# Hybrid mLSTM and differential attention block with squared-ReLU feed-forward and gate

A Trainium2 kernel in Tile, and a series of changes to it. Each change is traced through the code, then its result is given.

The first phase walks `ORDER`, projecting 512-token tiles for differential attention and for the mLSTM, and runs those two as generators between the projection matmuls. Each fp32 operand of the weight products is split into a rounded float32r part and its remainder, and three matmuls per product accumulate in PSUM. Weight groups pass through rings cut from `wbuf`, with one group loaded ahead by `next_w`, and some split groups are kept in the DRAM tile `wsd` and reloaded from there. The second phase handles two halves of 1024 tokens: output projection with residual (already done by `first_out` for the first 512 tokens), squared-ReLU feed-forward, and a tanh-based gate. Buffers are shared by hand-made rings over a few large tiles, and the tracked reads and writes of those bytes order the engines and the DMA transfers.

## The inputs

The reference program's inputs, by name, type and shape:

~~~text
x: float32 [1, 2048, 1024]
p: float32 [1, 1, 2048, 256]
attn_norm_g: float32 [1, 1024]
w_in: float32 [1, 1024, 3592]
conv_w: float32 [1, 4, 1024]
conv_b: float32 [1, 1024]
igate_b: float32 [1, 4]
fgate_b: float32 [1, 4]
mlstm_norm_g: float32 [1, 512]
q_norm_g: float32 [1, 64]
k_norm_g: float32 [1, 64]
lambda_q1: float32 [1, 64]
lambda_k1: float32 [1, 64]
lambda_q2: float32 [1, 64]
lambda_k2: float32 [1, 64]
attn_sub_norm_g: float32 [1, 512]
w_out: float32 [1, 1024, 1024]
mlp_norm_g: float32 [1, 1024]
w_up: float32 [1, 1024, 4096]
w_down: float32 [1, 4096, 1024]
ple_norm_g: float32 [1, 1024]
w_ple_gate: float32 [1, 1024, 1024]
w_ple_proj: float32 [1, 256, 1024]
~~~

## The kernel

This version passes the check below. Parts that the changes do not touch are left out, as marked.

~~~python
from contextlib import ExitStack
import concourse.bass as bass
import concourse.tile as tile
from concourse import mybir
from concourse._compat import with_exitstack
F32 = mybir.dt.float32
F32R = mybir.dt.float32r
BF16 = mybir.dt.bfloat16
AF = mybir.ActivationFunctionType
ALU = mybir.AluOpType
AX = mybir.AxisListType
PSUM = bass.MemoryType.PSUM
DRAM = bass.MemoryType.DRAM
P = 128
D = 1024
S = 2048
KT = D // P
NH = 4
FF = 4096
EPS = 1e-6
T1 = 512
NT1 = S // T1
T2 = 1024
NT2 = S // T2
LAM_INIT = 0.8 - 0.6
QSC = 128.0 ** -0.5
NW, NR, NKT, LEAD = 8, 2, 4, 4
PACE = 0.85
KSD = 1
NKS = 2
FY = 1.2
AHEAD = 1
MOVES = [(("z", "s"), ("z", "ta")), (), (("ta", "s"),), (("z", "s"),)]
ORDER = [("a", 0), ("a", 1), ("a", 2), ("m", 0), ("m", 1), ("a", 3), ("m", 2), ("m", 3)]
@with_exitstack
def hybrid_block(ctx: ExitStack, tc: tile.TileContext, a: dict, out: bass.AP):
    nc = tc.nc
    const = ctx.enter_context(tc.tile_pool(name="const", bufs=1))
    dram = ctx.enter_context(tc.tile_pool(name="dram", bufs=1, space=DRAM))
    shared = ctx.enter_context(tc.tile_pool(name="shared", bufs=1))
    banks = Banks(ctx.enter_context(tc.tile_pool(name="banks", bufs=1, space=PSUM)))
    yT = [dram.tile([D, T2], F32, name=f"yT_d{i}") for i in range(NT2)]
    hd = dram.tile([D, T1], F32, name="h_d")
    qkdr = dram.tile([NH, NT1, P, 4, T1], F32, name="qk_d")
    vdr = dram.tile([NH // 2, NT1, P, 4, 2 * P], F32, name="v_d")
    wsd = dram.tile([14, KT // 2, P, 4, 264], F32, name="ws_d")
    wbuf = shared.tile([P, 2 * NW * 528], F32R, name="wbuf")
    ubuf = shared.tile([P, 16 * T1], F32R, name="ubuf")
    ybuf = shared.tile([P, 3 * 1024], F32R, name="ybuf")
    pre = shared.tile([P, T1], F32, name="pre")
    acc0 = shared.tile([P, T1], F32, name="acc0")
    rbuf = shared.tile([P, max(4096, 3072 + NR * 528)], F32, name="rbuf")
    ident = const.tile([P, P], F32, name="ident")
    identr = const.tile([P, P], F32R, name="identr")
    identb = const.tile([P, P], BF16, name="identb")
    masks = const.tile([P, 2, P], BF16, name="masksb")
    ones = const.tile([P, P], F32, name="ones")
    nc.vector.memset(ones, 1.0)
    negh = const.tile([P, 1], F32, name="negh")
    g23 = const.tile([P, 3, KT], F32, name="g23")
    nc.vector.memset(negh, -0.5)
    warm = const.tile([P, 1], F32, name="warm")
    nc.scalar.activation(warm, negh, AF.Copy)
    def split(raw, hi, lo, eng=nc.gpsimd):
        nc.scalar.activation(hi, raw, AF.Copy)
        eng.tensor_tensor(out=lo, in0=raw, in1=hi.bitcast(F32), op=ALU.subtract)
    nb = T1 // P
    def rstd_col(sq, pc, v):
        for b in range(nb):
            nc.tensor.matmul(pc[:, b:b + 1], lhsT=sq[:, b * P:(b + 1) * P], rhs=ones[:, 0:1], start=True, stop=True)
        nc.vector.tensor_scalar(out=v, in0=pc[:, 0:nb], scalar1=1.0 / D, scalar2=EPS, op0=ALU.mult, op1=ALU.add)
        nc.gpsimd.tensor_tensor(out=v, in0=v, in1=negh.broadcast_to([P, nb]), op=ALU.pow)
    def spread(v, pb, out_t):
        for b in range(nb):
            nc.vector.tensor_scalar(out=out_t[:, b * P:(b + 1) * P], in0=ident, scalar1=v[:, b:b + 1], scalar2=None,
                                    op0=ALU.mult)
        nc.tensor.matmul(pb, lhsT=ones, rhs=out_t, start=True, stop=True)
        nc.vector.tensor_copy(out_t, pb)
    phase1(tc, a, wbuf, ubuf, rbuf, banks, yT, hd, qkdr, vdr, wsd, ident, identr, identb, masks, ones, negh, split, rstd_col, spread, acc0)
    phase2(tc, a, wbuf, ubuf, rbuf, ybuf, pre, acc0, g23, banks, yT, hd, out, split, rstd_col, spread)
def cut(buf, base, *dims, cast=None):
    n = 1
    for d in dims:
        n *= d
    t = buf[:, base:base + n]
    if cast:
        t = t.bitcast(cast)
    if len(dims) == 2:
        t = t.rearrange("p (a b) -> p a b", a=dims[0])
    elif len(dims) == 3:
        t = t.rearrange("p (a b c) -> p a b c", a=dims[0], b=dims[1])
    return t
class Ring:
    def __init__(self, pool):
        self.pool = pool
        self.sets = {}
    def put(self, tag, tiles):
        self.sets[tag] = [tiles, 0]
    def tile(self, shape, dtype, tag=None, name=None, bufs=1):
        tag = tag or name
        if tag not in self.sets:
            b = self.pool.tile([shape[0], bufs] + list(shape[1:]), dtype, name=f"{tag}_r")
            self.put(tag, [b[:, i] for i in range(bufs)])
        e = self.sets[tag]
        t = e[0][e[1] % len(e[0])]
        e[1] += 1
        return t
def mm3(nc, ps, pairs, start=True, stop=True):
    n = len(pairs)
    for i, (lh, ll, rh, rl) in enumerate(pairs):
        nc.tensor.matmul(ps, lhsT=lh, rhs=rh, start=(start and i == 0), stop=False)
        nc.tensor.matmul(ps, lhsT=lh, rhs=rl, start=False, stop=False)
        nc.tensor.matmul(ps, lhsT=ll, rhs=rh, start=False, stop=(stop and i == n - 1))
class Banks:
    def __init__(self, pool):
        self.b = [pool.tile([P, T1], F32, name=f"bank{i}") for i in range(8)]
    def deal(self, **n):
        self.rings, self.at = {}, {}
        i = 0
        for k, c in n.items():
            self.rings[k] = self.b[i:i + c]
            self.at[k] = 0
            i += c
        assert i <= 8
    def move(self, src, dst):
        r = self.rings[src]
        k = self.at[src] % len(r)
        b = r[k]
        self.rings[src] = r[k + 1:] + r[:k]
        self.at[src] = 0
        d = self.rings[dst]
        k = self.at[dst] % len(d)
        self.rings[dst] = d[k:] + [b] + d[:k]
        self.at[dst] = 0
    def tile(self, shape, dtype, tag):
        r = self.rings[tag]
        t = r[self.at[tag] % len(r)]
        self.at[tag] += 1
        return cut(t[0:shape[0]], 0, *shape[1:], cast=None if dtype == F32 else dtype)
def phase1(tc, a, wbuf, ubuf, rbuf, ps, yT, hd, qkdr, vdr, wsd, ident, identr, identb, masks, ones, negh, split, rstd_col, spread, acc0):
    nc = tc.nc
    with ExitStack() as ctx:
        pool = lambda name, bufs=1, **k: ctx.enter_context(tc.tile_pool(name=name, bufs=bufs, **k))
        pa = Ring(pool("p1a"))
        pu = Ring(pool("p1u"))
        st = Ring(pool("p1s"))
        pm = Ring(pool("p1m"))
        pc = pool("p1c")
        pw = Ring(None)
        pw.put("ws", [cut(wbuf, i * 1056, 2, 2, 264) for i in range(NW)])
        pu.put("xk", [cut(rbuf, i * 1024, KT, P) for i in range(2)])
        pu.put("sq", [cut(rbuf, 2048, KT, P)])
        pw.put("wraw", [cut(rbuf, 3072 + i * 528, 2, 264) for i in range(NR)])
        gcol = pc.tile([P, KT], F32, name="gcol")
        nc.sync.dma_start(gcol, a["attn_g"])
        cw = pc.tile([P, 8, 4], F32, name="cw")
        cb = pc.tile([P, 8], F32, name="cb")
        gb = pc.tile([P, 8], F32, name="gb")
        small = pc.tile([P, 16], F32, name="small")
        mg, sg, le, nlam, mrow = small[:, 0:4], small[:, 4:8], small[:, 8:10], small[:, 10:11], small[0:1, 11:15]
        qkg = pc.tile([P, 2, 64], F32, name="qkg")
        rope = pc.tile([P, 16, 2, 16], F32, name="rope")
        def constants():
# ... lines 164 to 170 left out
            nc.vector.tensor_scalar(out=cb, in0=cb, scalar1=0.5, scalar2=None, op0=ALU.mult)
            nc.sync.dma_start(gb, a["gate_b"].broadcast_to([P, 8]))
            nc.sync.dma_start(mg, a["mlstm_g"])
            nc.vector.tensor_scalar(out=mg, in0=mg, scalar1=0.5, scalar2=None, op0=ALU.mult)
            nc.sync.dma_start(sg, a["sub_g"])
            nc.vector.tensor_scalar(out=sg, in0=sg, scalar1=1.0 - LAM_INIT, scalar2=None, op0=ALU.mult)
            nc.sync.dma_start(qkg, a["qk_g"].broadcast_to([P, 2, 64]))
            nc.vector.tensor_scalar(out=qkg, in0=qkg, scalar1=8.0, scalar2=None, op0=ALU.mult)
            nc.sync.dma_start(rope, a["rope"])
            mtmp = pa.tile([P, 2 * P], F32, tag="vs", name="vs", bufs=2).rearrange("p (a b) -> p a b", a=2)
            nc.sync.dma_start(mtmp, a["masks"])
            nc.vector.tensor_copy(masks, mtmp)
            lv = pa.tile([P, 2 * P], F32, tag="vs", name="vs", bufs=2).rearrange("p (a b) -> p a b", a=4)
            nc.sync.dma_start(lv, a["lam"].broadcast_to([P, 4, 64]))
            nc.vector.tensor_tensor(out=lv[:, 0:4:2], in0=lv[:, 0:4:2], in1=lv[:, 1:4:2], op=ALU.mult)
            nc.vector.tensor_reduce(out=le, in_=lv[:, 0:4:2], op=ALU.add, axis=AX.X)
            nc.scalar.activation(le, le, AF.Exp)
            nc.vector.tensor_tensor(out=nlam, in0=le[:, 1:2], in1=le[:, 0:1], op=ALU.subtract)
            nc.vector.tensor_scalar(out=nlam, in0=nlam, scalar1=LAM_INIT, scalar2=None, op0=ALU.subtract)
        sel = pc.tile([P, 16], F32R, name="sel")
        tail = pc.tile([P, 8, 3], F32, name="tail")
        nc.vector.memset(tail, 0.0)
        nc.vector.memset(mrow, 0.0)
        C1 = [pc.tile([P, 129], F32, name=f"C1_{h}") for h in range(NH)]
        w_in = a["w_in"]
        Uh = cut(ubuf, 0, 4, KT, P)
        Ul = cut(ubuf, 4096, 4, KT, P)
        gB = gcol.unsqueeze(2).broadcast_to([P, KT, P])
        pl = lambda t: t.rearrange("p a b -> p (a b)")
        kept, late_st = set(), []
        flat4 = lambda t: t.bitcast(F32).rearrange("p a b c -> p (a b) c")
        def store_w(lag):
            while len(late_st) > lag:
                ws, g, k, n = late_st.pop(0)
                nc.sync.dma_start(wsd[g, k // 2, :, :, :n], flat4(ws)[:, :, :n])
        def load_w(g, width, keep, first=False):
            r = []
            for k in range(0, KT, 2):
                ws = pw.tile([P, 2, 2, 264], F32R, tag="ws")
                hi, lo = ws[:, 0, :, :width], ws[:, 1, :, :width]
                if g in kept:
                    store_w(0)
                    nc.sync.dma_start(flat4(ws)[:, :, :width], wsd[g, k // 2, :, :, :width])
                    r += [(hi[:, i], lo[:, i]) for i in range(2)]
                    continue
                raw = pw.tile([P, 2, 264], F32, tag="wraw")[:, :, :width]
                nc.sync.dma_start(raw, w_in[g, :, k:k + 2, :width])
                if first and k % 4 == 0:
                    nc.vector.tensor_copy(hi, raw)
                    nc.vector.tensor_tensor(out=lo, in0=raw, in1=hi.bitcast(F32), op=ALU.subtract)
                else:
                    split(raw, hi, lo)
                r += [(hi[:, i], lo[:, i]) for i in range(2)]
                if keep:
                    late_st.append((ws, g, k, width))
                store_w(2)
            if keep:
                kept.add(g)
            return r
        wseq, wq = [], []
        for kind, j in ORDER:
            if kind == "a":
                wseq += [(8 + g, 256 if g else 264, j == (0 if g >= 3 else 1)) for g in range(6)]
            else:
                wseq += [(g, 256, j == 0) for g in (0, 1, 2, 3, 4, 5, 7, 6)]
        def next_w():
            while wseq and len(wq) < 1 + AHEAD:
                wq.append(load_w(*wseq.pop(0)))
            return wq.pop(0)
        def u_front(j, tb):
            if rcol[j] is None:
                rcol[j] = pc.tile([P, 2, 4], F32, name=f"rcol{j}")
                stats.add(j)
            xk = pu.tile([P, KT, P], F32, tag="xk", name="xk")
            start = j == 0 and tb == 0 and j in stats
            if start:
                for k in range(KT):
# ... lines 248 to 257 left out
            if j in stats:
                sq = pu.tile([P, KT, P], F32, tag="sq", name="sq", bufs=1)
                acc = pu.tile([P, P], F32, tag="acc", name="acc", bufs=2)
# ... lines 261 to 269 left out
        def u_back(j, tb, xk, acc):
            if xk is not None:
                split(xk, Uh[:, tb], Ul[:, tb], nc.gpsimd if j and tb % 2 else nc.vector)
            if acc is not None:
                r = rcol[j]
                c = r[:, 0, tb:tb + 1]
                pr = ps.tile([P, 1], F32, "m")
                nc.tensor.matmul(pr, lhsT=acc, rhs=ones[:, 0:1], start=True, stop=True)
                nc.vector.tensor_scalar(out=c, in0=pr, scalar1=1.0 / D, scalar2=EPS, op0=ALU.mult, op1=ALU.add)
                nc.gpsimd.tensor_tensor(out=c, in0=c, in1=negh, op=ALU.pow)
                nc.vector.tensor_scalar(out=r[:, 1, tb:tb + 1], in0=c, scalar1=0.5, scalar2=None, op0=ALU.mult)
        def make_u(j, fronts):
            for tb in range(4):
                u_back(j, tb, *(fronts.pop(0) if fronts else u_front(j, tb)))
            stats.discard(j)
# ... lines 285 to 287 left out
        def step_m(n=1):
            while n and todo:
                try:
                    next(todo[0])
                    n -= 1
                except StopIteration:
                    todo.pop(0)
        def flush_m():
            while todo:
                step_m()
        def nat(W, tb, n, z):
            prs = [(Uh[:, tb, k], Ul[:, tb, k], W[k][0][:, :n], W[k][1][:, :n]) for k in range(KT)]
            for q in range(2):
                mm3(nc, z[:, :n], prs[4 * q:4 * q + 4], q == 0, q == 1)
                step_m(1)
                yield 1.4
        def trn(W, m, z):
            b = slice(m * P, (m + 1) * P)
            prs = [(W[k][0][:, b], W[k][1][:, b], Uh[:, :, k], Ul[:, :, k]) for k in range(KT)]
            for q in range(4):
                mm3(nc, z.rearrange("p (a b) -> p a b", a=4), prs[2 * q:2 * q + 2], q == 0, q == 3)
                step_m(1)
                yield 1.4
        cols = [[] for _ in range(NT1)]
        def z_attn(j, ahead):
            late = []
            for g in range(6):
# ... lines 315 to 317 left out
                W = next_w()
                if g == 0:
                    G = pm.tile([P, 2, NH, 4], F32, tag="G", name="G", bufs=1)
                for tb in range(4):
                    z = ps.tile([P, T1], F32, "z")
# ... lines 323 to 328 left out
                    if g % 3 == 0:
                        vs = pa.tile([P, 2 * P], F32, tag="vs", name="vs", bufs=2)
                        nc.scalar.activation(vs, z[:, 0:256], AF.Copy, scale=r)
                        nc.sync.dma_start(vdr[g // 3, j, :, tb], vs)
                    else:
                        h = 2 * (g // 3) + g % 3 - 1
                        KS = qk_prep(nc, pa, st, 4 * j + tb, z, r, qkg, rope, negh, j < KSD)
# ... lines 336 to 342 left out
        def z_mlstm(j, ahead):
            rrow = pu.tile([P, T1], F32, tag="row", name="row", bufs=1)
            spread(rcol[j][:, 0], ps.tile([P, T1], F32, "m"), rrow)
            for h in range(NH):
                V1 = pm.tile([P, 4, 129], F32, tag="V1", name="V1", bufs=2)
                og = pm.tile([P, 4, P], F32, tag="og", name="og", bufs=2)
                qk = []
                def vo():
                    W = next_w()
                    for tb in range(4):
                        z = ps.tile([P, T1], F32, "z")
                        yield from nat(W, tb, 256, z)
                        nc.scalar.activation(V1[:, tb, 0:128], z[:, 0:128], AF.Copy, scale=rcol[j][:, 0, tb:tb + 1])
                        nc.scalar.activation(og[:, tb], z[:, 128:256], AF.Tanh, scale=rcol[j][:, 1, tb:tb + 1])
                    nc.vector.memset(V1[:, :, 128:129], 1.0)
                def qkt():
                    W = next_w()
                    for m in range(2):
                        z = ps.tile([P, T1], F32, "z")
                        yield from trn(W, m, z)
                        blk = 4 * m + h
                        zc = pm.tile([P, 3 + T1], F32, tag="zc", name="zc", bufs=2)
# ... lines 365 to 367 left out
                        cv = pm.tile([P, T1], F32, tag="cv", name="cv", bufs=1)
# ... lines 369 to 374 left out
                        th = pm.tile([P, T1], F32, tag="qT" if m == 0 else "kT", name="qkT", bufs=1)
# ... lines 376 to 386 left out
        def attention():
            KK, VV, YO, Q, F, B = {}, {}, {}, {}, {}, {}
            n = len(units)
            def load_q(u):
                j, h, tb = units[u]
                qt = pa.tile([P, 2, 2, 2 * P], F32R, tag="QT", name="QT", bufs=2)
                for e in range(2):
                    for d in range(2):
                        nc.sync.dma_start(qt[d * 64:(d + 1) * 64, e].bitcast(F32),
                                          qkdr[h, j, e * 64:(e + 1) * 64, 0:2, tb * P:(tb + 2) * P])
                Q[u] = Q[u + 1] = qt
            for u in range(n + 2):
                fg, bg = iter(()), iter(())
                v = u
                if v < n:
# ... lines 402 to 412 left out
                    if tb == 0:
                        KK[h] = []
                        for jj in range(j + 1):
                            kt = pa.tile([P, 2, T1], F32R, tag="KT", name="kt", bufs=NKT)
# ... lines 417 to 422 left out
                if 0 <= v < n:
                    j, h, tb = units[v]
                    if tb == 0:
                        VV[h] = []
                        for jj in range(j + 1):
                            vt = pa.tile([P, 4, P], F32, tag="V", name="vt", bufs=4)
# ... lines 429 to 438 left out
                while live:
# ... lines 440 to 444 left out
                    if first:
                        first = False
                        v = u - 2
                        if 0 <= v < n:
                            j, h, tb = units[v]
                            if tb == 0:
                                YO[h] = pa.tile([P, T1], F32, tag="yo", name="yo", bufs=1)
                            py = ps.tile([P, P], F32, "ta")
# ... lines 453 to 456 left out
        def first_out():
# ... lines 458 to 462 left out
            def load(m):
                raw = pw.tile([P, KT, P], F32, tag="oraw")
                hi = pw.tile([P, KT, P], F32R, tag="ohi")
                lo = pw.tile([P, KT, P], F32R, tag="olo")
                nc.sync.dma_start(raw, a["w_out"][m])
                split(raw, hi, lo)
                return hi, lo
            Y = []
            for k in range(KT):
                raw = pu.tile([P, T1], F32, tag="yraw")
# ... lines 473 to 478 left out
            W = [load(0), load(1)]
            for m in range(KT):
                hi, lo = W.pop(0)
                hm = pu.tile([P, T1], F32, tag="hm")
                nc.sync.dma_start(hm, a["xT"][m * P:(m + 1) * P, 0:T1])
                z = ps.tile([P, T1], F32, "z")
                for q in range(4):
                    mm3(nc, z, [(hi[:, k], lo[:, k], Y[k][:, 0], Y[k][:, 1]) for k in (2 * q, 2 * q + 1)], q == 0, q == 3)
                    step_m(1)
                    yield 1.4
                nc.vector.tensor_tensor(out=hm, in0=z, in1=hm, op=ALU.add)
                sq = pu.tile([P, T1], F32, tag="yraw") if m else acc0
                nc.scalar.activation(sq, hm, AF.Square)
                if m:
                    nc.gpsimd.tensor_tensor(out=acc0, in0=acc0, in1=sq, op=ALU.add)
                nc.sync.dma_start(hd[m * P:(m + 1) * P], hm)
                if m + 2 < KT:
                    W.append(load(m + 2))
        def project():
            fronts = []
            for i, (kind, j) in enumerate(ORDER):
                if i == 0 or j != ORDER[i - 1][1]:
                    make_u(j, fronts)
                def ahead():
                    if i + 1 < len(ORDER) and ORDER[i + 1][1] != j:
                        fronts.extend(u_front(ORDER[i + 1][1], tb) for tb in range(2))
                yield from (z_mlstm if kind == "m" else z_attn)(j, ahead)
                if kind == "a":
                    done.add(j)
            yield from first_out()
# ... lines 509 to 539 left out
def gates(tc, nc, pm, ps, G, mrow, ident, ones, cols):
    g = lambda shape, nm: pm.tile(shape, F32, tag="g_" + nm, name="g_" + nm, bufs=1)
# ... lines 542 to 550 left out
    pt = ps.tile([P, 2, P], F32, "m")
# ... lines 552 to 560 left out
    p2 = ps.tile([1, 2, NH, 4], F32, "m")
# ... lines 562 to 574 left out
    p3 = ps.tile([16, 2], F32, "m")
# ... lines 576 to 579 left out
    X = q[:, 3]
# ... lines 581 to 584 left out
    X2 = pm.tile([P, P], F32R, tag="g_X", name="g_X", bufs=3)
# ... lines 586 to 596 left out
    p4 = ps.tile([P, 5, 16], F32, "m")
# ... lines 598 to 600 left out
    ct = pm.tile([P, 5, 16], F32, tag="g_ct", name="g_ct", bufs=3)
# ... lines 602 to 604 left out
def mlstm(tc, nc, pm, ps, st, j, h, qT, kT, V1, og, cols, C1, mg, sel, ident, identb, masks, negh, yT):
    X, ct = cols
    N1 = pm.tile([P, 4, 129], F32, tag="N1", name="N1", bufs=1)
    ss = st.tile([P, 4], F32, tag="mss", name="mss", bufs=4)
    for c in range(4):
# ... lines 610 to 612 left out
        p1 = ps.tile([P, 3, P], F32, "m")
# ... lines 614 to 617 left out
        Dm = pm.tile([P, P], F32, tag="Dm", name="Dm", bufs=2)
        nc.scalar.activation(Dm, p1[:, 0], AF.Exp, bias=ct[:, 0, r:r + 1])
        nc.vector.scalar_tensor_tensor(out=Dm, in0=p1[:, 1], scalar=QSC, in1=Dm, op0=ALU.mult, op1=ALU.mult)
        kw = pm.tile([P, P], F32, tag="kw", name="kw", bufs=2)
# ... lines 622 to 624 left out
        p2 = ps.tile([P, 3, 129], F32, "m")
# ... lines 626 to 632 left out
        else:
            I1 = pm.tile([P, 129], F32, tag="I1", name="I1", bufs=1)
# ... lines 635 to 637 left out
        scr = pm.tile([P, P], BF16, tag="scr", name="scr", bufs=1)
        nc.scalar.activation(scr, N1[:, c, 0:128], AF.Square, accum_out=ss[:, c:c + 1])
        yield
    dd = st.tile([P, 4], F32, tag="mdd", name="mdd", bufs=4)
# ... lines 642 to 654 left out
    py = ps.tile([P, 4, P], F32, "m")
    for c in range(4):
        nc.tensor.transpose(py[:, c], og[:, c], ident)
    yo = pm.tile([P, T1], F32, tag="yo", name="yo", bufs=1)
    nc.scalar.activation(yo, py.rearrange("p a b -> p (a b)"), AF.Copy, scale=mg)
    nc.sync.dma_start(yT[j // 2][h * P:(h + 1) * P, (j % 2) * T1:(j % 2 + 1) * T1], yo)
    yield
def qk_prep(nc, pa, st, i, z, r, qkg, rope, negh, on_dve):
    flat = lambda t: t.rearrange("p a b -> p (a b)")
    qn = pa.tile([P, 4, 64], F32, tag="qn", name="qn", bufs=3)
    nc.scalar.activation(flat(qn), z[:, 0:256], AF.Copy, scale=r)
    fresh = "qscr" not in pa.sets
    scr = pa.tile([P, 4, 65], F32, tag="qscr", name="qscr", bufs=1)
    if fresh:
        nc.vector.memset(scr[:, :, 64:65], 64.0 * EPS)
    rn = st.tile([P, 4], F32, tag="rn", name="rn", bufs=4)
    nc.scalar.activation(scr[:, :, 0:64], z[:, 0:256].rearrange("p (a b) -> p a b", a=4), AF.Square, scale=r)
    nc.vector.tensor_reduce(out=rn, in_=scr, op=ALU.add, axis=AX.X)
    nc.gpsimd.tensor_tensor(out=rn, in0=rn, in1=negh.broadcast_to([P, 4]), op=ALU.pow)
    for e in range(4):
        nc.vector.scalar_tensor_tensor(out=qn[:, e], in0=qn[:, e], scalar=rn[:, e:e + 1], in1=qkg[:, e // 2],
                                       op0=ALU.mult, op1=ALU.mult)
    cc = rope[:, i, 0].unsqueeze(1)
    ssn = rope[:, i, 1].unsqueeze(1)
    t1 = pa.tile([P, 4, 16], F32, tag="t1", name="t1", bufs=2)
    t2 = pa.tile([P, 4, 16], F32, tag="t2", name="t2", bufs=2)
    nc.vector.tensor_tensor(out=t1, in0=qn[:, :, 0:16], in1=cc.broadcast_to([P, 4, 16]), op=ALU.mult)
    nc.vector.tensor_tensor(out=t2[:, :, 0:8], in0=qn[:, :, 8:16], in1=ssn[:, :, 0:8].broadcast_to([P, 4, 8]), op=ALU.mult)
    nc.vector.tensor_tensor(out=t2[:, :, 8:16], in0=qn[:, :, 0:8], in1=ssn[:, :, 8:16].broadcast_to([P, 4, 8]), op=ALU.mult)
    nc.vector.tensor_tensor(out=qn[:, :, 0:16], in0=t1, in1=t2, op=ALU.add)
    KS = pa.tile([P, 4, 2, 64], F32R, tag="KS", name="KS", bufs=NKS)
    if on_dve:
# ... lines 687 to 691 left out
def k_out(nc, pa, ps, identr, KS, dst, on_dve):
    pk = ps.tile([P, 4, P], F32R, "m")
    for m in range(4):
        nc.tensor.transpose(pk[:, m], KS[:, m].rearrange("p a b -> p (a b)"), identr)
    ks = pa.tile([P, 4, P], F32R, tag="kst", name="kst", bufs=2)
    if on_dve:
        nc.vector.tensor_copy(ks, pk.bitcast(F32))
    else:
        nc.scalar.activation(ks, pk.bitcast(F32), AF.Copy)
    nc.sync.dma_start(dst, ks.bitcast(F32))
def attn_front(nc, pa, ps, st, i, QT, KK, nlam, identb, masks, out):
# ... lines 703 to 710 left out
    PP = []
    lp = st.tile([P, 2, 4], F32, tag="lp", name="lp", bufs=3)
    mxp = st.tile([P, 2, 4], F32, tag="mxp", name="mxp", bufs=3)
    mx = st.tile([P, 2], F32, tag="mx", name="mx", bufs=3)
    for m in range(2):
        row, sps = [], []
        for ci, (c0, n) in enumerate(chunks):
            Sp = ps.tile([P, T1], F32, "s")
# ... lines 719 to 729 left out
        for ci, (c0, n) in enumerate(chunks):
            pp = pa.tile([P, T1], F32, tag=f"PP{m}", name="pp", bufs=4 * (2 - m))
# ... lines 732 to 736 left out
    ll = st.tile([P, 2], F32, tag="ll", name="ll", bufs=4)
    nc.vector.tensor_reduce(out=ll, in_=lp[:, :, 0:nch], op=ALU.add, axis=AX.X)
    sc = st.tile([P, 2], F32, tag="sc", name="sc", bufs=3)
    nc.vector.reciprocal(sc[:, 0:1], ll[:, 1:2])
    nc.vector.scalar_tensor_tensor(out=sc[:, 0:1], in0=ll[:, 0:1], scalar=nlam, in1=sc[:, 0:1], op0=ALU.mult, op1=ALU.mult)
    for ci, (c0, n) in enumerate(chunks):
        A = PP[0][ci]
# ... lines 744 to 746 left out
def attn_back(nc, pa, ps, st, i, h, front, VV, ident, negh, out):
    chunks, PP, ll = front
    ats = []
    for ci, (c0, n) in enumerate(chunks):
        A = PP[ci]
        pt = ps.tile([P, T1], F32, "ta")
        for b in range(n // P):
            nc.tensor.transpose(pt[:, b * P:(b + 1) * P], A[:, b * P:(b + 1) * P], ident)
        at = pa.tile([P, T1], F32, tag="at", name="at", bufs=4)
# ... lines 756 to 761 left out
    po = ps.tile([P, P], F32, "ta")
# ... lines 763 to 767 left out
    y = pa.tile([P, P], F32, tag="ya", name="ya", bufs=2)
    nc.scalar.activation(y, po, AF.Copy)
    ss = st.tile([P, 2], F32, tag="ass", name="ass", bufs=3)
    scr = pa.tile([P, P], BF16, tag="ascr", name="ascr", bufs=1)
    nc.scalar.activation(scr, y, AF.Square, accum_out=ss[:, 0:1])
    nc.vector.scalar_tensor_tensor(out=ss[:, 1:2], in0=ll[:, 0:1], scalar=EPS, in1=ll[:, 0:1], op0=ALU.mult, op1=ALU.mult)
    nc.vector.scalar_tensor_tensor(out=ss[:, 0:1], in0=ss[:, 0:1], scalar=1.0 / P, in1=ss[:, 1:2], op0=ALU.mult, op1=ALU.add)
    nc.gpsimd.tensor_tensor(out=ss[:, 0:1], in0=ss[:, 0:1], in1=negh, op=ALU.pow)
    nc.vector.tensor_scalar(out=y, in0=y, scalar1=ss[:, 0:1], scalar2=None, op0=ALU.mult)
    out.append(y)
    yield 0.5
def phase2(tc, a, wbuf, ubuf, rbuf, ybuf, pre, acc0, g23, banks, yT, hd, out, split, rstd_col, spread):
    nc = tc.nc
    NP = FF // (2 * P)
    with ExitStack() as ctx:
        pool = lambda name, bufs=1, **k: ctx.enter_context(tc.tile_pool(name=name, bufs=bufs, **k))
        pc = pool("p2")
        pt = pacc = pw = ph = pact = Ring(pc)
        banks.deal(x=4, mm=4)
        pw.put("rawx", [cut(rbuf, 0, 4, T1)])
        pw.put("rawo", [cut(rbuf, i * 1024, 2, T1) for i in range(2)])
        pw.put("raw", [rbuf[:, 2048 + i * T1:2048 + (i + 1) * T1] for i in range(2)])
        pw.put("w", [cut(wbuf, i * 1024, 2, T1) for i in range(6)])
        pc.tile([P, 96], F32, name="gap")
        us = pc.tile([P, 20, 2, T1], F32R, name="U_r")
# ... lines 793 to 795 left out
        more = pc.tile([P, 4, T1], F32, name="tmp_r")
# ... lines 797 to 799 left out
        acc2 = pc.tile([P, T1], F32, name="acc2")
# ... lines 801 to 805 left out
        def act():
            return pact.tile([P, 2, T1], F32R, tag="act")
        def tmp():
            return pt.tile([P, T1], F32, tag="tmp")
        def psum(tag="mm"):
            return banks.tile([P, T1], F32, tag)
        def tt(out, x, y, op, eng=nc.vector):
            eng.tensor_tensor(out=out, in0=x, in1=y, op=op)
        def halves(t, raw, eng=nc.gpsimd):
            split(raw, t[:, 0], t[:, 1], eng)
        def slot():
            return pw.tile([P, 2, T1], F32R, tag="w")
        blocks = lambda s: [(s[:, 0, i * P:(i + 1) * P], s[:, 1, i * P:(i + 1) * P]) for i in range(4)]
        def wsplit(raw):
            s = slot()
            halves(s, raw)
            return blocks(s)
        def wload(src):
            raw = pw.tile([P, T1], F32, tag="raw")
            nc.sync.dma_start(raw, src.rearrange("p a b -> p (a b)"))
            return wsplit(raw)
        def wload8(src):
            raw = pw.tile([P, 2, T1], F32, tag="rawo")
            nc.sync.dma_start(raw.rearrange("p a b -> p (a b)"), src.rearrange("p a b -> p (a b)"))
            i = pw.sets["w"][1] % 6
            if i == 5:
                return wsplit(raw[:, 0]) + wsplit(raw[:, 1])
            v = cut(wbuf, i * 1024, 2, 2, T1)
            split(raw, v[:, :, 0], v[:, :, 1])
            return blocks(slot()) + blocks(slot())
        def prod(p, w, o, start=True, stop=True, on=False):
            n = len(w)
            for i, ((wh, wl), t) in enumerate(zip(w, o)):
                uh, ul = t[:, 0], t[:, 1]
                for q, (l, r) in enumerate(((wh, uh), (wh, ul), (wl, uh))):
                    nc.tensor.matmul(p, lhsT=l, rhs=r, start=start and i == q == 0, stop=stop and i == n - 1 and q == 2,
                                     skip_group_check=on)
        class Pair:
            def __init__(self, src):
                raw = pw.tile([P, 4, T1], F32, tag="rawx")
# ... lines 846 to 861 left out
            def second(self, sink):
# ... lines 863 to 881 left out
                sink(0, 1, self.u2, self.u2)
        def square(acc, h, first):
            if first:
                nc.scalar.activation(acc, h, AF.Square)
            else:
                sq = tmp()
                nc.scalar.activation(sq, h, AF.Square)
                tt(acc, acc, sq, ALU.add, nc.gpsimd)
        def stat(acc, tag="mm"):
            v = pacc.tile([P, 4], F32, tag="rs4", name="rs4", bufs=2)
            rstd_col(acc, psum(tag), v)
            spread(v, psum(tag), acc)
            return acc
        def scaled(out, h, g):
            nc.scalar.activation(out, h, AF.Copy, scale=g)
        def gained(t, h, g):
            nc.scalar.activation(t[:, 0], h, AF.Copy, scale=g)
            stt(t[:, 1], h, g, t[:, 0].bitcast(F32), ALU.mult, ALU.subtract)
        def load_y(hf, j, k0=0, n=KT):
            y = []
            for k in range(k0, k0 + n):
                y.append((T2o + T3o)[k] if j == 0 else act() if k < 5 else (Y22[3], T1o[3], T4o[3])[k - 5])
                raw = pt.tile([P, T1], F32, tag="pre") if hf == 0 and k < 3 else tmp()
                nc.sync.dma_start(raw, yT[hf][k * P:(k + 1) * P, j * T1:(j + 1) * T1])
                halves(y[-1], raw, nc.vector)
            return y
        Ynext = None
        def stt(out, x, s, y, op0, op1):
            nc.vector.scalar_tensor_tensor(out=out, in0=x, scalar=s, in1=y, op0=op0, op1=op1)
        for hf in range(NT2):
            tj = lambda j: slice(hf * T2 + j * T1, hf * T2 + (j + 1) * T1)
            H = [[None, None] for _ in range(KT)]
            accs = [pacc.tile([P, T1], F32, tag="acc2") for _ in range(2)]
            order = [q + 4 * i for q in range(4) for i in range(2)]
            def residual(m, j, y):
                hm = H[m][j] = ph.tile([P, T1], F32, tag="h", name="h", bufs=16)
                nc.sync.dma_start(hm, a["xT"][m * P:(m + 1) * P, tj(j)])
                p = psum()
                prod(p, wload8(a["w_out"][m]), y)
                tt(hm, p, hm, ALU.add)
                square(accs[j], hm, m == 0)
            def first_half(m):
                gained((Y11 if m < 4 else Y21)[m % 4], H[m][0], g2[:, 0, m:m + 1])
            if hf == 0:
                Y = load_y(0, 1)
            else:
                for m in order:
                    residual(m, 0, Ynext[0])
                    first_half(m)
                    if m == 1:
                        Ynext[1] += load_y(1, 1, 5, 3)
                Y = Ynext[1]
            for m in order:
                if hf == 0:
                    hm = H[m][0] = ph.tile([P, T1], F32, tag="h", name="h", bufs=16)
                    nc.sync.dma_start(hm, hd[m * P:(m + 1) * P])
                residual(m, 1, Y)
                if hf == 0:
                    first_half(m)
                q = m % 4
                gp, gm = g2[:, 0, m:m + 1], g2[:, 1, m:m + 1]
                if m < 4:
                    hg = tmp()
                    scaled(hg, H[m][1], gp)
                    t1 = tmp()
                    stt(t1, H[m][0], gm, hg, ALU.mult, ALU.add)
                else:
                    if q < 3:
                        halves(T1o[q], t1, nc.vector)
                    y = tmp()
                    scaled(y, H[m][1], gp)
                    tt(hg, y, hg, ALU.subtract)
                    halves(T3o[q], hg, nc.vector)
                    if q == 3:
                        halves(T1o[q], t1, nc.vector)
                    tt(t1, y, t1, ALU.subtract)
                    halves(T2o[q], t1, nc.vector)
                    stt(t1, H[m][0], gp, t1, ALU.mult, ALU.subtract)
                    halves(T4o[q], t1, nc.vector)
                    halves(Y22[q], y, nc.vector)
            R = []
            def up_sink(hid, make):
                def sink(i, j, src, t):
                    o = make()
                    hid[(i, j)] = o
                    stt(t, src, 0.0, R[j], ALU.max, ALU.mult)
                    nc.scalar.activation(t, t, AF.Square)
                    halves(o, t, nc.vector)
                return sink
            def down(p, hid, q):
                w = wload(a["w_down"][p, q])
                for mi in range(2):
                    m = q + 4 * mi
                    for j in range(2):
                        ps = psum()
                        prod(ps, w[2 * mi:2 * mi + 2], [hid[(i, j)] for i in range(2)])
                        tt(H[m][j], ps, H[m][j], ALU.add)
# ... lines 979 to 990 left out
            accs3 = [pacc.tile([P, T1], F32, tag="acc2") for _ in range(2)]
            PT = [T4o[0:2], T4o[2:4]]
# ... lines 993 to 998 left out
            for q in range(4):
# ... lines 1000 to 1002 left out
                def part(x, mi, j):
                    if x == 0:
                        pss[(mi, j)] = psum()
                    prod(pss[(mi, j)], ws[x][2 * mi:2 * mi + 2], [hids[x - 2][(i, j)] for i in range(2)], x == 0, x == 1)
# ... lines 1007 to 1009 left out
                for mi, j in four:
# ... lines 1011 to 1013 left out
                    m = q + 4 * mi
                    tt(H[m][j], pss[(mi, j)], H[m][j], ALU.add)
                    gained(U3[j][m], H[m][j], g3[:, m:m + 1])
                    square(accs3[j], H[m][j], m == 0)
            R3 = []
            for m in range(KT):
                w = wload8(a["w_gate"][m])
                if m % 2 == 0:
                    we = wload(a["w_proj"][m // 2])
                ps, pes = [], []
                for j in range(2):
                    ps.append(psum("x"))
                    prod(ps[j], w, U3[j])
                    pes.append(psum())
# ... lines 1028 to 1030 left out
                for j in range(2):
                    t = tmp()
                    tt(t, ps[j], R3[j], ALU.mult)
                    nc.scalar.activation(t, t, AF.Tanh, scale=0.5)
                    stt(t, t, 1.0, pes[j], ALU.add, ALU.mult)
                    stt(H[m][j], t, 0.5, H[m][j], ALU.mult, ALU.add)
                    nc.sync.dma_start(out[m * P:(m + 1) * P, tj(j)], H[m][j])
                if hf + 1 < NT2 and m == 1:
                    Ynext = [load_y(hf + 1, 0)]
                if hf + 1 < NT2 and m == 4:
                    Ynext.append(load_y(hf + 1, 1, 0, 5))
def kernel(**inputs):
# ... lines 1043 to 1073 left out
    def stat(m, nm):
        return ca(m.reshape(KT, P, nm, P).transpose(2, 1, 0, 3))
    def quad(m, n):
        return ca(m.reshape(2, 4, P, n, 2, P).transpose(3, 2, 4, 0, 1, 5).reshape(n, P, 4, 4, P))
# ... lines 1078 to 1103 left out
    for name, v in arr.items():
        arrays[f"in_{name}_dram"] = v
        aps[name] = nc.dram_tensor(f"in_{name}_dram", v.shape, mybir.dt.from_np(v.dtype), kind="ExternalInput").ap()
    out = nc.dram_tensor("out_0_dram", (D, S), F32, kind="ExternalOutput").ap()
# ... lines 1108 to 1112 left out
~~~

## The check

Each version is built for the chip and then run in the instruction-level simulator with its race detector on. The run must end, and the outputs must be finite and agree with the reference within bounds. A version can fail by a data race (a PSUM bank conflict among them), a semaphore race, a deadlock, NaN or inf, wrong values, a read of memory that it has not written, or a refusal by the build. The simulator fills memory that was never written with NaN and refuses most reads of bytes that still belong to an earlier tile. Tile gives a tile its slot at its first write; tiles of one tag take their slots in the order in which the code first writes them, while other ready work may be reordered; a deadlock over slots is found when the kernel is built.

## Change 1, to the kernel above

~~~diff
--- before.py
+++ after.py
@@ -43,7 +43,7 @@
     hd = dram.tile([D, T1], F32, name="h_d")
     qkdr = dram.tile([NH, NT1, P, 4, T1], F32, name="qk_d")
     vdr = dram.tile([NH // 2, NT1, P, 4, 2 * P], F32, name="v_d")
-    wsd = dram.tile([14, KT // 2, P, 4, 264], F32, name="ws_d")
+    wsd = dram.tile([14, KT // 2, P, 2 * 2 * 264], F32, name="ws_d")
     wbuf = shared.tile([P, 2 * NW * 528], F32R, name="wbuf")
     ubuf = shared.tile([P, 16 * T1], F32R, name="ubuf")
     ybuf = shared.tile([P, 3 * 1024], F32R, name="ybuf")
@@ -198,19 +198,17 @@
         gB = gcol.unsqueeze(2).broadcast_to([P, KT, P])
         pl = lambda t: t.rearrange("p a b -> p (a b)")
         kept, late_st = set(), []
-        flat4 = lambda t: t.bitcast(F32).rearrange("p a b c -> p (a b) c")
-        def store_w(lag):
-            while len(late_st) > lag:
-                ws, g, k, n = late_st.pop(0)
-                nc.sync.dma_start(wsd[g, k // 2, :, :, :n], flat4(ws)[:, :, :n])
+        def store_w(n):
+            while len(late_st) > n:
+                ws, g, k = late_st.pop(0)
+                nc.sync.dma_start(wsd[g, k // 2], ws.bitcast(F32).rearrange("p a b c -> p (a b c)"))
         def load_w(g, width, keep, first=False):
             r = []
             for k in range(0, KT, 2):
                 ws = pw.tile([P, 2, 2, 264], F32R, tag="ws")
                 hi, lo = ws[:, 0, :, :width], ws[:, 1, :, :width]
                 if g in kept:
-                    store_w(0)
-                    nc.sync.dma_start(flat4(ws)[:, :, :width], wsd[g, k // 2, :, :, :width])
+                    nc.sync.dma_start(ws.bitcast(F32).rearrange("p a b c -> p (a b c)"), wsd[g, k // 2])
                     r += [(hi[:, i], lo[:, i]) for i in range(2)]
                     continue
                 raw = pw.tile([P, 2, 264], F32, tag="wraw")[:, :, :width]
@@ -222,7 +220,7 @@
                     split(raw, hi, lo)
                 r += [(hi[:, i], lo[:, i]) for i in range(2)]
                 if keep:
-                    late_st.append((ws, g, k, width))
+                    late_st.append((ws, g, k))
                 store_w(2)
             if keep:
                 kept.add(g)
~~~

The change stores and reloads each kept `ws` tile through `wsd` as a full contiguous row and drops the `store_w(0)` call before a reload. Two things are to be checked: whether every pending `late_st` entry reaches `wsd` before its `ws` slot is reused and its row is reloaded, and whether all 264 columns a full-row store reads have been written when `width` is 256.

`wseq` loads groups 8 to 13 for attention tile 0, again for tile 1, then tile 2; each group takes four of the `NW` = 8 slots. In tile 1 groups 8, 9 and 10 are appended to `late_st`, and `store_w(2)` leaves `k` = 4 and 6 of group 10 pending. Groups 11 to 13 are in `kept` and leave by `continue`, so group 12 refills slots 2 and 3, and tile 2 reloads `wsd[10, 2]` and `wsd[10, 3]` with no store made. That fault lies later in the order.

In tile 0 only group 8 has `width` 264. Group 8 takes slots 0 to 3, group 9 slots 4 to 7, group 10 slots 0 to 3, group 11 slots 4 to 7. Group 11 is the first with `keep`; at `k` = 4 three entries are pending and slot 4 is stored. The store reads all 1056 columns of that part of `wbuf`, but both users wrote 256 of each 264, so 4 × 8 columns were never written. On a chip this padding would be copied and never multiplied.

Verdict: it reads memory that it has not written, or goes out of bounds.

Result: the version read memory that it had not written, or went out of bounds.

~~~text
RuntimeError: Attempt to read data for sbuf tensor wbuf_80 (id: 6) accessed memory that's partially uninitialized
~~~

## Change 2, to the kernel above

~~~diff
--- before.py
+++ after.py
@@ -43,7 +43,6 @@
     hd = dram.tile([D, T1], F32, name="h_d")
     qkdr = dram.tile([NH, NT1, P, 4, T1], F32, name="qk_d")
     vdr = dram.tile([NH // 2, NT1, P, 4, 2 * P], F32, name="v_d")
-    wsd = dram.tile([14, KT // 2, P, 4, 264], F32, name="ws_d")
     wbuf = shared.tile([P, 2 * NW * 528], F32R, name="wbuf")
     ubuf = shared.tile([P, 16 * T1], F32R, name="ubuf")
     ybuf = shared.tile([P, 3 * 1024], F32R, name="ybuf")
@@ -76,7 +75,7 @@
                                     op0=ALU.mult)
         nc.tensor.matmul(pb, lhsT=ones, rhs=out_t, start=True, stop=True)
         nc.vector.tensor_copy(out_t, pb)
-    phase1(tc, a, wbuf, ubuf, rbuf, banks, yT, hd, qkdr, vdr, wsd, ident, identr, identb, masks, ones, negh, split, rstd_col, spread, acc0)
+    phase1(tc, a, wbuf, ubuf, rbuf, banks, yT, hd, qkdr, vdr, ident, identr, identb, masks, ones, negh, split, rstd_col, spread, acc0)
     phase2(tc, a, wbuf, ubuf, rbuf, ybuf, pre, acc0, g23, banks, yT, hd, out, split, rstd_col, spread)
 def cut(buf, base, *dims, cast=None):
     n = 1
@@ -137,7 +136,7 @@
         t = r[self.at[tag] % len(r)]
         self.at[tag] += 1
         return cut(t[0:shape[0]], 0, *shape[1:], cast=None if dtype == F32 else dtype)
-def phase1(tc, a, wbuf, ubuf, rbuf, ps, yT, hd, qkdr, vdr, wsd, ident, identr, identb, masks, ones, negh, split, rstd_col, spread, acc0):
+def phase1(tc, a, wbuf, ubuf, rbuf, ps, yT, hd, qkdr, vdr, ident, identr, identb, masks, ones, negh, split, rstd_col, spread, acc0):
     nc = tc.nc
     with ExitStack() as ctx:
         pool = lambda name, bufs=1, **k: ctx.enter_context(tc.tile_pool(name=name, bufs=bufs, **k))
@@ -147,7 +146,9 @@
         pm = Ring(pool("p1m"))
         pc = pool("p1c")
         pw = Ring(None)
-        pw.put("ws", [cut(wbuf, i * 1056, 2, 2, 264) for i in range(NW)])
+        half = NW * 528
+        for tag, base in (("whi", 0), ("wlo", half)):
+            pw.put(tag, [cut(wbuf, base + i * 528, 2, 264) for i in range(NW)])
         pu.put("xk", [cut(rbuf, i * 1024, KT, P) for i in range(2)])
         pu.put("sq", [cut(rbuf, 2048, KT, P)])
         pw.put("wraw", [cut(rbuf, 3072 + i * 528, 2, 264) for i in range(NR)])
@@ -197,42 +198,27 @@
         Ul = cut(ubuf, 4096, 4, KT, P)
         gB = gcol.unsqueeze(2).broadcast_to([P, KT, P])
         pl = lambda t: t.rearrange("p a b -> p (a b)")
-        kept, late_st = set(), []
-        flat4 = lambda t: t.bitcast(F32).rearrange("p a b c -> p (a b) c")
-        def store_w(lag):
-            while len(late_st) > lag:
-                ws, g, k, n = late_st.pop(0)
-                nc.sync.dma_start(wsd[g, k // 2, :, :, :n], flat4(ws)[:, :, :n])
-        def load_w(g, width, keep, first=False):
+        def load_w(g, width, first=False):
             r = []
             for k in range(0, KT, 2):
-                ws = pw.tile([P, 2, 2, 264], F32R, tag="ws")
-                hi, lo = ws[:, 0, :, :width], ws[:, 1, :, :width]
-                if g in kept:
-                    store_w(0)
-                    nc.sync.dma_start(flat4(ws)[:, :, :width], wsd[g, k // 2, :, :, :width])
-                    r += [(hi[:, i], lo[:, i]) for i in range(2)]
-                    continue
                 raw = pw.tile([P, 2, 264], F32, tag="wraw")[:, :, :width]
+                hi = pw.tile([P, 2, 264], F32R, tag="whi")
+                lo = pw.tile([P, 2, 264], F32R, tag="wlo")
                 nc.sync.dma_start(raw, w_in[g, :, k:k + 2, :width])
+                hi, lo = hi[:, :, :width], lo[:, :, :width]
                 if first and k % 4 == 0:
                     nc.vector.tensor_copy(hi, raw)
                     nc.vector.tensor_tensor(out=lo, in0=raw, in1=hi.bitcast(F32), op=ALU.subtract)
                 else:
                     split(raw, hi, lo)
                 r += [(hi[:, i], lo[:, i]) for i in range(2)]
-                if keep:
-                    late_st.append((ws, g, k, width))
-                store_w(2)
-            if keep:
-                kept.add(g)
             return r
         wseq, wq = [], []
         for kind, j in ORDER:
             if kind == "a":
-                wseq += [(8 + g, 256 if g else 264, j == (0 if g >= 3 else 1)) for g in range(6)]
+                wseq += [(8, 264)] + [(8 + g, 256) for g in range(1, 6)]
             else:
-                wseq += [(g, 256, j == 0) for g in (0, 1, 2, 3, 4, 5, 7, 6)]
+                wseq += [(g, 256) for g in (0, 1, 2, 3, 4, 5, 7, 6)]
         def next_w():
             while wseq and len(wq) < 1 + AHEAD:
                 wq.append(load_w(*wseq.pop(0)))
@@ -773,7 +759,7 @@
     nc.vector.scalar_tensor_tensor(out=ss[:, 1:2], in0=ll[:, 0:1], scalar=EPS, in1=ll[:, 0:1], op0=ALU.mult, op1=ALU.mult)
     nc.vector.scalar_tensor_tensor(out=ss[:, 0:1], in0=ss[:, 0:1], scalar=1.0 / P, in1=ss[:, 1:2], op0=ALU.mult, op1=ALU.add)
     nc.gpsimd.tensor_tensor(out=ss[:, 0:1], in0=ss[:, 0:1], in1=negh, op=ALU.pow)
-    nc.vector.tensor_scalar(out=y, in0=y, scalar1=ss[:, 0:1], scalar2=None, op0=ALU.mult)
+    nc.gpsimd.tensor_scalar(out=y, in0=y, scalar1=ss[:, 0:1], scalar2=None, op0=ALU.mult)
     out.append(y)
     yield 0.5
 def phase2(tc, a, wbuf, ubuf, rbuf, ybuf, pre, acc0, g23, banks, yT, hd, out, split, rstd_col, spread):
@@ -827,12 +813,7 @@
         def wload8(src):
             raw = pw.tile([P, 2, T1], F32, tag="rawo")
             nc.sync.dma_start(raw.rearrange("p a b -> p (a b)"), src.rearrange("p a b -> p (a b)"))
-            i = pw.sets["w"][1] % 6
-            if i == 5:
-                return wsplit(raw[:, 0]) + wsplit(raw[:, 1])
-            v = cut(wbuf, i * 1024, 2, 2, T1)
-            split(raw, v[:, :, 0], v[:, :, 1])
-            return blocks(slot()) + blocks(slot())
+            return wsplit(raw[:, 0]) + wsplit(raw[:, 1])
         def prod(p, w, o, start=True, stop=True, on=False):
             n = len(w)
             for i, ((wh, wl), t) in enumerate(zip(w, o)):
~~~

The change removes the `wsd` weight cache, splits `ws` into `whi` and `wlo` rings, moves the scaling of `y` to `nc.gpsimd`, and splits each `wload8` half separately. Two things are to be checked: whether the `whi` and `wlo` slots outlive their group's matmuls while `next_w` loads ahead, and whether `wload8` still returns its eight blocks in the order `prod` expects.

`load_w` draws one `whi` and one `wlo` per pass of `range(0, KT, 2)`, so four of each per group from rings of `NW` = 8. `whi` covers columns 0 to 4223 of `wbuf` and `wlo` 4224 to 8447, which is the whole tile without overlap. Group n+2 is the first to reuse group n's slots, and `next_w`, untouched, loads it in the call that hands out group n+1. The removed `ws` ring also gave four of eight slots to every group, kept or not, so each slot is recycled at the same statement as in the passing kernel.

`raw` holds `KT` blocks of 128 columns in order, so `raw[:, 0]` is k = 0 to 3 and `raw[:, 1]` is k = 4 to 7. Each `wsplit` fills one `slot()` and returns its four `blocks`, and the concatenation gives eight pairs in the order that `prod` zips with `o`.

The scaling of `y` uses only SBUF tiles, because `nc.scalar.activation(y, po, AF.Copy)` has already left PSUM, which GpSimd cannot reach (the Trainium skill, "PSUM — Partial Sum Buffer").

Verdict: it passes the check.

Result: the version passed the check.

## Change 3, to the kernel above

~~~diff
--- before.py
+++ after.py
@@ -487,10 +487,6 @@
                     step_m(1)
                     yield 1.4
                 nc.vector.tensor_tensor(out=hm, in0=z, in1=hm, op=ALU.add)
-                sq = pu.tile([P, T1], F32, tag="yraw") if m else acc0
-                nc.scalar.activation(sq, hm, AF.Square)
-                if m:
-                    nc.gpsimd.tensor_tensor(out=acc0, in0=acc0, in1=sq, op=ALU.add)
                 nc.sync.dma_start(hd[m * P:(m + 1) * P], hm)
                 if m + 2 < KT:
                     W.append(load(m + 2))
@@ -663,17 +659,16 @@
     flat = lambda t: t.rearrange("p a b -> p (a b)")
     qn = pa.tile([P, 4, 64], F32, tag="qn", name="qn", bufs=3)
     nc.scalar.activation(flat(qn), z[:, 0:256], AF.Copy, scale=r)
-    fresh = "qscr" not in pa.sets
-    scr = pa.tile([P, 4, 65], F32, tag="qscr", name="qscr", bufs=1)
-    if fresh:
-        nc.vector.memset(scr[:, :, 64:65], 64.0 * EPS)
+    scr = pa.tile([P, 4, 64], F32, tag="qscr", name="qscr", bufs=1)
     rn = st.tile([P, 4], F32, tag="rn", name="rn", bufs=4)
-    nc.scalar.activation(scr[:, :, 0:64], z[:, 0:256].rearrange("p (a b) -> p a b", a=4), AF.Square, scale=r)
+    nc.scalar.activation(flat(scr), flat(qn), AF.Square)
     nc.vector.tensor_reduce(out=rn, in_=scr, op=ALU.add, axis=AX.X)
+    nc.vector.tensor_scalar(out=rn, in0=rn, scalar1=1.0 / 64, scalar2=EPS, op0=ALU.mult, op1=ALU.add)
     nc.gpsimd.tensor_tensor(out=rn, in0=rn, in1=negh.broadcast_to([P, 4]), op=ALU.pow)
-    for e in range(4):
-        nc.vector.scalar_tensor_tensor(out=qn[:, e], in0=qn[:, e], scalar=rn[:, e:e + 1], in1=qkg[:, e // 2],
-                                       op0=ALU.mult, op1=ALU.mult)
+    qg = pa.tile([P, 4, 64], F32, tag="qg", name="qg", bufs=1)
+    (nc.gpsimd if i % 2 else nc.vector).tensor_tensor(out=qg.rearrange("p (a b) c -> p a b c", a=2), in0=qn.rearrange("p (a b) c -> p a b c", a=2),
+                            in1=qkg.unsqueeze(2).broadcast_to([P, 2, 2, 64]), op=ALU.mult)
+    nc.vector.tensor_tensor(out=qn, in0=qg, in1=rn.unsqueeze(2).broadcast_to([P, 4, 64]), op=ALU.mult)
     cc = rope[:, i, 0].unsqueeze(1)
     ssn = rope[:, i, 1].unsqueeze(1)
     t1 = pa.tile([P, 4, 16], F32, tag="t1", name="t1", bufs=2)
~~~

The change removes the square accumulation from `first_out` and rewrites the normalisation in `qk_prep` to use a mean, with gain and `rn` applied as two broadcast multiplies. Two things are to be checked: whether the factor already applied to `qkg` in `constants` matches the new scale of `rn`, and whether `acc0` holds the sums of squares that `phase2` needs for the first half.

`constants` still multiplies `qkg` by 8.0. The removed code took the inverse root of 64 squares plus `64.0 * EPS`, one eighth of the inverse RMS, and the 8.0 cancelled that eighth. The new `rn` applies `1.0 / 64` first and is the inverse RMS itself, so normalised queries and keys come out 8 times too large. Those values are all written, so only the comparison of outputs at the end could expose them.

The removed lines of `first_out` built `acc0`: `AF.Square` wrote it at m = 0, and `nc.gpsimd.tensor_tensor` added to it at m = 1 to 7. After the residual add, `hm` now goes to `hd` alone. In `phase2` at `hf == 0`, `H[m][0]` is loaded from `hd` without a `square`, and `residual(m, 1, Y)` fills only `accs[1]`; the sum for column 0 has to arrive in the `acc0` handed over. `stat` gives such a sum to `rstd_col`, whose four matmuls read its 512 columns as `lhsT`. `acc0` is unwritten there, and the read is refused before any output is compared.

Verdict: it reads memory that it has not written, or goes out of bounds.

Result: the version read memory that it had not written, or went out of bounds.

~~~text
RuntimeError: Attempt to read data for sbuf tensor acc0_84 (id: 10) accessed memory that's uninitialized
~~~

## Change 4, on top of change 2

~~~diff
--- before.py
+++ after.py
@@ -176,7 +176,6 @@
             nc.sync.dma_start(sg, a["sub_g"])
             nc.vector.tensor_scalar(out=sg, in0=sg, scalar1=1.0 - LAM_INIT, scalar2=None, op0=ALU.mult)
             nc.sync.dma_start(qkg, a["qk_g"].broadcast_to([P, 2, 64]))
-            nc.vector.tensor_scalar(out=qkg, in0=qkg, scalar1=8.0, scalar2=None, op0=ALU.mult)
             nc.sync.dma_start(rope, a["rope"])
             mtmp = pa.tile([P, 2 * P], F32, tag="vs", name="vs", bufs=2).rearrange("p (a b) -> p a b", a=2)
             nc.sync.dma_start(mtmp, a["masks"])
@@ -649,17 +648,16 @@
     flat = lambda t: t.rearrange("p a b -> p (a b)")
     qn = pa.tile([P, 4, 64], F32, tag="qn", name="qn", bufs=3)
     nc.scalar.activation(flat(qn), z[:, 0:256], AF.Copy, scale=r)
-    fresh = "qscr" not in pa.sets
-    scr = pa.tile([P, 4, 65], F32, tag="qscr", name="qscr", bufs=1)
-    if fresh:
-        nc.vector.memset(scr[:, :, 64:65], 64.0 * EPS)
+    scr = pa.tile([P, 4, 64], F32, tag="qscr", name="qscr", bufs=1)
     rn = st.tile([P, 4], F32, tag="rn", name="rn", bufs=4)
-    nc.scalar.activation(scr[:, :, 0:64], z[:, 0:256].rearrange("p (a b) -> p a b", a=4), AF.Square, scale=r)
+    nc.scalar.activation(flat(scr), flat(qn), AF.Square)
     nc.vector.tensor_reduce(out=rn, in_=scr, op=ALU.add, axis=AX.X)
+    nc.vector.tensor_scalar(out=rn, in0=rn, scalar1=1.0 / 64, scalar2=EPS, op0=ALU.mult, op1=ALU.add)
     nc.gpsimd.tensor_tensor(out=rn, in0=rn, in1=negh.broadcast_to([P, 4]), op=ALU.pow)
-    for e in range(4):
-        nc.vector.scalar_tensor_tensor(out=qn[:, e], in0=qn[:, e], scalar=rn[:, e:e + 1], in1=qkg[:, e // 2],
-                                       op0=ALU.mult, op1=ALU.mult)
+    qg = pa.tile([P, 4, 64], F32, tag="qg", name="qg", bufs=1)
+    (nc.gpsimd if i % 2 else nc.vector).tensor_tensor(out=qg.rearrange("p (a b) c -> p a b c", a=2), in0=qn.rearrange("p (a b) c -> p a b c", a=2),
+                            in1=qkg.unsqueeze(2).broadcast_to([P, 2, 2, 64]), op=ALU.mult)
+    nc.vector.tensor_tensor(out=qn, in0=qg, in1=rn.unsqueeze(2).broadcast_to([P, 4, 64]), op=ALU.mult)
     cc = rope[:, i, 0].unsqueeze(1)
     ssn = rope[:, i, 1].unsqueeze(1)
     t1 = pa.tile([P, 4, 16], F32, tag="t1", name="t1", bufs=2)
@@ -813,7 +811,12 @@
         def wload8(src):
             raw = pw.tile([P, 2, T1], F32, tag="rawo")
             nc.sync.dma_start(raw.rearrange("p a b -> p (a b)"), src.rearrange("p a b -> p (a b)"))
-            return wsplit(raw[:, 0]) + wsplit(raw[:, 1])
+            i = pw.sets["w"][1] % 6
+            if i == 5:
+                return wsplit(raw[:, 0]) + wsplit(raw[:, 1])
+            v = cut(wbuf, i * 1024, 2, 2, T1)
+            split(raw, v[:, :, 0], v[:, :, 1])
+            return blocks(slot()) + blocks(slot())
         def prod(p, w, o, start=True, stop=True, on=False):
             n = len(w)
             for i, ((wh, wl), t) in enumerate(zip(w, o)):
~~~

The change rewrites the normalisation in `qk_prep` around a mean and a `qg` tile, drops the 8.0 scaling of `qkg`, and lets `wload8` split two slots at once. Two things are to be checked: whether `rn` and the unscaled `qkg` together give the reference normalisation, and whether the view `v` of `wbuf` covers exactly the slots the two following `slot()` calls return.

`flat(qn)` already carries the scale `r`, and `AF.Square` of it fills all 4 × 64 columns of `scr`. The reduction, `1.0 / 64`, `EPS` and the power of -0.5 from `negh` make `rn` the full inverse RMS. The sum form that it replaces gave one eighth of this, which the dropped 8.0 restored, so the bare `qkg` now fits. In the view `"p (a b) c -> p a b c"` with a = 2, head e lies at a = e // 2, so the broadcast gives each head `qkg[:, e // 2]`. `qg` is a tile of its own, so the last multiply overwrites `qn` only after `qn` has been read. On odd `i` GpSimd touches SBUF tiles only.

Slot s of ring `w` is `cut(wbuf, s * 1024, 2, T1)`. `i` is the ring's count modulo 6, read before either draw, and `v` starts at `i * 1024` and spans 2048 columns. For `i` = 0 to 4 these are slots `i` and `i + 1`, which the two `slot()` calls return in that order. At `i` = 5 the next pair is 5 and 0, and two `wsplit` calls serve it.

Verdict: it passes the check.

Result: the version passed the check.

## Change 5, on top of change 4

~~~diff
--- before.py
+++ after.py
@@ -895,54 +895,50 @@
         for hf in range(NT2):
             tj = lambda j: slice(hf * T2 + j * T1, hf * T2 + (j + 1) * T1)
             H = [[None, None] for _ in range(KT)]
-            accs = [pacc.tile([P, T1], F32, tag="acc2") for _ in range(2)]
+            accs = []
             order = [q + 4 * i for q in range(4) for i in range(2)]
-            def residual(m, j, y):
-                hm = H[m][j] = ph.tile([P, T1], F32, tag="h", name="h", bufs=16)
-                nc.sync.dma_start(hm, a["xT"][m * P:(m + 1) * P, tj(j)])
-                p = psum()
-                prod(p, wload8(a["w_out"][m]), y)
-                tt(hm, p, hm, ALU.add)
-                square(accs[j], hm, m == 0)
-            def first_half(m):
-                gained((Y11 if m < 4 else Y21)[m % 4], H[m][0], g2[:, 0, m:m + 1])
-            if hf == 0:
-                Y = load_y(0, 1)
-            else:
+            for j in range(2):
+                acc = pacc.tile([P, T1], F32, tag="acc2")
+                accs.append(acc)
+                Y = []
+                if hf or j:
+                    Y = Ynext if j == 0 else load_y(hf, j)
                 for m in order:
-                    residual(m, 0, Ynext[0])
-                    first_half(m)
-                    if m == 1:
-                        Ynext[1] += load_y(1, 1, 5, 3)
-                Y = Ynext[1]
-            for m in order:
-                if hf == 0:
-                    hm = H[m][0] = ph.tile([P, T1], F32, tag="h", name="h", bufs=16)
-                    nc.sync.dma_start(hm, hd[m * P:(m + 1) * P])
-                residual(m, 1, Y)
-                if hf == 0:
-                    first_half(m)
-                q = m % 4
-                gp, gm = g2[:, 0, m:m + 1], g2[:, 1, m:m + 1]
-                if m < 4:
-                    hg = tmp()
-                    scaled(hg, H[m][1], gp)
-                    t1 = tmp()
-                    stt(t1, H[m][0], gm, hg, ALU.mult, ALU.add)
-                else:
-                    if q < 3:
-                        halves(T1o[q], t1, nc.vector)
-                    y = tmp()
-                    scaled(y, H[m][1], gp)
-                    tt(hg, y, hg, ALU.subtract)
-                    halves(T3o[q], hg, nc.vector)
-                    if q == 3:
-                        halves(T1o[q], t1, nc.vector)
-                    tt(t1, y, t1, ALU.subtract)
-                    halves(T2o[q], t1, nc.vector)
-                    stt(t1, H[m][0], gp, t1, ALU.mult, ALU.subtract)
-                    halves(T4o[q], t1, nc.vector)
-                    halves(Y22[q], y, nc.vector)
+                    hm = ph.tile([P, T1], F32, tag="h", name="h", bufs=16)
+                    H[m][j] = hm
+                    if not Y:
+                        nc.sync.dma_start(hm, hd[m * P:(m + 1) * P])
+                    else:
+                        nc.sync.dma_start(hm, a["xT"][m * P:(m + 1) * P, tj(j)])
+                        p = psum()
+                        prod(p, wload8(a["w_out"][m]), Y)
+                        tt(hm, p, hm, ALU.add)
+                    square(acc, hm, m == 0)
+                    q = m % 4
+                    gp, gm = g2[:, 0, m:m + 1], g2[:, 1, m:m + 1]
+                    if j == 0:
+                        t = tmp()
+                        scaled(t, hm, gp)
+                        halves((Y11 if m < 4 else Y21)[q], t, nc.vector)
+                    elif m < 4:
+                        hg = tmp()
+                        scaled(hg, hm, gp)
+                        t1 = tmp()
+                        stt(t1, H[m][0], gm, hg, ALU.mult, ALU.add)
+                    else:
+                        if q < 3:
+                            halves(T1o[q], t1, nc.vector)
+                        y = tmp()
+                        scaled(y, hm, gp)
+                        tt(hg, y, hg, ALU.subtract)
+                        halves(T3o[q], hg, nc.vector)
+                        if q == 3:
+                            halves(T1o[q], t1, nc.vector)
+                        tt(t1, y, t1, ALU.subtract)
+                        halves(T2o[q], t1, nc.vector)
+                        stt(t1, H[m][0], gp, t1, ALU.mult, ALU.subtract)
+                        halves(T4o[q], t1, nc.vector)
+                        halves(Y22[q], y, nc.vector)
             R = []
             def up_sink(hid, make):
                 def sink(i, j, src, t):
@@ -997,7 +993,9 @@
                     part(1, mi, j)
                     m = q + 4 * mi
                     tt(H[m][j], pss[(mi, j)], H[m][j], ALU.add)
-                    gained(U3[j][m], H[m][j], g3[:, m:m + 1])
+                    t = tmp()
+                    scaled(t, H[m][j], g3[:, m:m + 1])
+                    halves(U3[j][m], t, nc.vector)
                     square(accs3[j], H[m][j], m == 0)
             R3 = []
             for m in range(KT):
@@ -1019,10 +1017,8 @@
                     stt(t, t, 1.0, pes[j], ALU.add, ALU.mult)
                     stt(H[m][j], t, 0.5, H[m][j], ALU.mult, ALU.add)
                     nc.sync.dma_start(out[m * P:(m + 1) * P, tj(j)], H[m][j])
-                if hf + 1 < NT2 and m == 1:
-                    Ynext = [load_y(hf + 1, 0)]
-                if hf + 1 < NT2 and m == 4:
-                    Ynext.append(load_y(hf + 1, 1, 0, 5))
+                if m == 1 and hf + 1 < NT2:
+                    Ynext = load_y(hf + 1, 0)
 def kernel(**inputs):
     import numpy as np
     import concourse.bacc as bacc
~~~

The change restructures the residual stage of `phase2` into one loop over `j`, recomputes squares from `hd`, replaces `gained` calls with `scaled` and `halves`, and prefetches only `Ynext` for `j == 0`. Two things are to be checked: whether each `acc` starts fresh and sums all eight `hm` squares, and whether the tiles `load_y` fills for `j == 1` overlap no operand still to be read.

`acc` is drawn once per `j`, before the loop over `order`, which is 0, 4, 1, 5, 2, 6, 3, 7. The first trip has m = 0, so `square` writes all of `acc` with `AF.Square`, whatever the buffer held; the seven other trips each add one square. `hm` is complete by then: it comes from `hd` when `Y` is empty, at `hf` = 0 and `j` = 0, and otherwise from `tt(hm, p, hm, ALU.add)`. Every `acc` sums eight squares.

For `j == 1`, `load_y` fills five `act()` tiles and `Y22[3]`, `T1o[3]` and `T4o[3]`. The call follows the whole `j == 0` loop, whose matmuls, at `hf` = 1, read `Ynext` in `T2o + T3o` and whose results go to `Y11` and `Y21`. At `hf` = 1 it also follows the entire gate loop of `hf` = 0, so those readers are issued earlier. Inside the `j == 1` loop, m = 4, 5 and 6 write index q = 0 to 2. Index 3 is written only at m = 7, after that trip's `prod`, the last reader of `Y`. The loop draws no `act()`.

Verdict: it passes the check.

Result: the version passed the check.

## Change 6, on top of change 2

~~~diff
--- before.py
+++ after.py
@@ -813,7 +813,12 @@
         def wload8(src):
             raw = pw.tile([P, 2, T1], F32, tag="rawo")
             nc.sync.dma_start(raw.rearrange("p a b -> p (a b)"), src.rearrange("p a b -> p (a b)"))
-            return wsplit(raw[:, 0]) + wsplit(raw[:, 1])
+            i = pw.sets["w"][1] % 6
+            if i == 5:
+                return wsplit(raw[:, 0]) + wsplit(raw[:, 1])
+            v = cut(wbuf, i * 1024, 2, 2, T1)
+            split(raw, v[:, :, 0], v[:, :, 1])
+            return blocks(slot()) + blocks(slot())
         def prod(p, w, o, start=True, stop=True, on=False):
             n = len(w)
             for i, ((wh, wl), t) in enumerate(zip(w, o)):
~~~

The change makes `wload8` split both halves of `raw` at once into two adjacent `wbuf` slots, keeping the two-step path when `i == 5`. Two things are to be checked: whether `v` spans exactly the slots that the next two `slot()` calls return for every other `i`, and whether `v[:, :, 0]` and `v[:, :, 1]` match the high and low planes that `blocks` reads.

Ring `w` has six slots, and slot s is `cut(wbuf, s * 1024, 2, T1)`, columns s × 1024 to s × 1024 + 1023. `Ring.tile` returns entry count % 6 and then raises the count; `pw.sets["w"][1]` is that count, read before either draw. `v` starts at `i * 1024` and spans 2 × 2 × 512 = 2048 columns. For `i` = 0 to 4 this is slots `i` and `i + 1`, ending at column 6143 for `i` = 4, and the two `slot()` calls return exactly these in order. `wload` draws single slots, so `i` = 5 can occur; then the pair is 5 and 0, not adjacent, and the two `wsplit` calls draw them one by one.

Element (a, b, c) of `v` lies at `i * 1024` + a × 1024 + b × 512 + c, so `v[:, a, b]` is plane b of slot `i` + a. `split` puts the rounded `raw[:, a]` in plane 0 and the remainder in plane 1, and `blocks` takes `s[:, 0]` as high and `s[:, 1]` as low. The first `blocks` list is k = 0 to 3 and the second k = 4 to 7, as `prod` pairs them with `o`.

Verdict: it passes the check.

Result: the version passed the check.
